# A change to a kernel

A Trainium2 kernel in raw Bass. Each change is traced through the code before it is run; then its result is given, and at the end why.

## The inputs

From the reference program:

~~~python
D_MODEL = 1024
BATCH = 1
SEQ = 512
DEPTH = 2
HEAD_DIM = 64
ROPE_THETA = 10000.0
EPS = 1e-6
N_MIXERS = 2
DIL_GROUPS = ((128, 1), (512, 4), (2048, 16))
N_DIL_GROUPS = len(DIL_GROUPS)
DIL_HEADS = D_MODEL // HEAD_DIM
DIL_WIDTH = DIL_HEADS * HEAD_DIM
DIL_IN = 3 * N_DIL_GROUPS * DIL_WIDTH + DIL_WIDTH
DIFF_HEADS = D_MODEL // HEAD_DIM // 2
DIFF_QK_DIM = HEAD_DIM
DIFF_V_DIM = 2 * HEAD_DIM
DIFF_WIDTH = DIFF_HEADS * DIFF_V_DIM
DIFF_QK_WIDTH = 2 * DIFF_HEADS * DIFF_QK_DIM
DIFF_IN = 2 * DIFF_QK_WIDTH + 2 * DIFF_WIDTH
Q_BLOCK = 128
N_DIL_LAYERS = (DEPTH + 1) // 2
N_DIFF_LAYERS = DEPTH // 2
MEM_LEN = 256
MIX_WIDTH = D_MODEL
ML_HEADS = 4
ML_WIDTH = MIX_WIDTH // 2
ML_HD = ML_WIDTH // ML_HEADS
ML_CHUNK = 64
RG_WIDTH = MIX_WIDTH - ML_WIDTH
RG_BLOCKS = 4
RG_BW = RG_WIDTH // RG_BLOCKS
RG_CONV = 4
RG_C = 8.0
IN_COLS = 4 * ML_WIDTH + 2 * ML_HEADS + 2 * RG_WIDTH
SW_HEADS = 16
SW_KV_HEADS = 4
SW_HD = D_MODEL // SW_HEADS
SW_WINDOW = 128
X_HEADS = 4
def setup_inputs(seed=0):
    out = dict(first_inputs(seed))
    for name, value in second_inputs(seed + 1).items():
        if name != "x":
            out[name + "_2"] = value
    return out
def setup_inputs(seed=0):
    import zlib
    import numpy as np
    out = dict(_drawn_inputs(seed))
    spreads = {}
    factors = {'diff_lambda_q2': 3.062,
     'diff_lambda_k2': 8.0,
     'ev_conv_b_2': 3.679,
     'ev_rg_ba_2': 8.0,
     'ev_rg_bx_2': 8.0,
     'od_sinks_2': 3.437,
     'g_mix_post_2': 4.487,
     'g_x_pre_2': 4.908,
     'g_x_post_2': 4.224,
     'g_mem_2': 3.17,
     'g_ff_pre_2': 4.633,
     'g_ff_post_2': 4.893}
    for name, (base, spread) in spreads.items():
        noise = np.random.default_rng([zlib.crc32(name.encode()), seed]).standard_normal(out[name].shape)
        drawn = base * np.exp(spread * noise) if base else spread * noise
        out[name] = __import__('jax').numpy.asarray(drawn.astype(out[name].dtype))
    for name, factor in factors.items():
        out[name] = (out[name] * factor).astype(out[name].dtype)
    return out
~~~

## The kernel

This version passes the check below. Parts that the changes do not touch are left out, as marked.

~~~python
import math
from contextlib import ExitStack
import numpy as np
import concourse.bass as bass
from concourse import mybir
F32 = mybir.dt.float32
F32R = mybir.dt.float32r
BF16 = mybir.dt.bfloat16
I32 = mybir.dt.int32
ALU = mybir.AluOpType
ACT = mybir.ActivationFunctionType
AX = mybir.AxisListType.X
S = 512
# ... lines 14 to 24 left out
D_RING, G_RING = 5, 4
# ... lines 26 to 32 left out
    at = 0
# ... lines 34 to 39 left out
NCOLS = _cols()
# ... lines 41 to 43 left out
BASE = {}
_at = 0
for _n, _c in PHASE_TILES:
    BASE[_n] = _at
    _at += _c
N_TILES = _at
N_D = BASE["dil_out"]
GAINS_POST = {"dil": 0, "diff": 1, "ev": 2, "sw": 3, "x0": 4, "x1": 5, "ff0": 6, "ff1": 7}
def build(nc, x, mem, positions, tiles, cols, post, consts, masks, maskd_in, rgw, out, upto="all"):
    ctx = ExitStack()
    with ctx:
        def sb(name, shape, dt=F32):
            return ctx.enter_context(nc.sbuf_tensor(name, shape, dt))
        def sem(name):
            return ctx.enter_context(nc.semaphore(name))
        H = sb("H", [P, TT, D])
        F = sb("F", [P, KT, S])
        uh = sb("uh", [P, KT, S], F32R)
        ul = sb("ul", [P, KT, S], F32R)
# ... lines 63 to 69 left out
        pos = sb("pos", [P, S], I32)
        colv = sb("colv", [P, NCOLS])
# ... lines 72 to 78 left out
        hid_sb = sb("hid_sb", [P, 2, 2, 4, S], F32R)
# ... lines 80 to 86 left out
        PS = ctx.enter_context(nc.psum_tensor("PS", [P, 8, 512], F32))
# ... lines 88 to 90 left out
        Tps = PS[:, TB0:TB0 + 2, :].rearrange("p b n -> p (b n)")
        loaded = [[sem(f"half_tile_loaded_{s}_{h}") for h in range(2)] for s in range(2)]
        hi_ready = sem("hi_ready")
# ... lines 94 to 100 stand in the diff
        mem_in = sem("mem_in")
        out_done = sem("out_done")
        keys_mirrored = [sem("keys_mirrored_0"), sem("keys_mirrored_1")]
# ... lines 104 to 116 left out
        xn_ready = sem("xn_ready")
        tr_ready = sem("tr_ready")
        uh_ready = sem("uh_ready")
        u_ready = sem("u_ready")
# ... lines 121 to 140 left out
        head_done = sem("head_done")
# ... lines 142 to 148 left out
        class Count:
            def __init__(self):
                self.n = {}
            def get(self, key):
                return self.n.get(key, 0)
            def add(self, key, k=1):
                self.n[key] = self.n.get(key, 0) + k
# ... lines 156 to 159 left out
        n_tiles = N_TILES if upto == "all" else BASE[upto] + dict(PHASE_TILES)[upto]
        def slot_of(n):
            return n % D_RING if n < N_D else (n - N_D) % G_RING
        def w_of(part, slot):
            if slot == G_RING:
                return w5[:, int(part is wl), :]
            return part[:, slot, :]
# ... lines 167 to 172 stand in the diff
        def draw(a): return wk(512 * (a % 2))
        def swp(a): return wk(15360 + 512 * (a % 2))
        def dq(p, g): return wk(1024 + 512 * (3 * p + g))
# ... lines 176 to 217 left out
        def sraw(a): return wk(512 * (a % 2))
# ... lines 219 to 222 left out
        def sq_(t): return wk(3072 + 512 * t)
# ... lines 224 to 247 left out
        dspare, spare = stat[:, 124:125], stat[:, 125:126]
# ... lines 249 to 259 left out
        PLAIN, MOVED, MOVED_MEM = [0, 1, 2, 3, 4, 5, 6, 7], [0, 1, 7, 2, 3, 4, 5, 6], [0, 1, 7, 2, 5, 6, 3, 4]
# ... lines 261 to 268 left out
        def early(heads):
            first = [(0, t, k) for k in range(heads) for t in range(3)] + [(0, 3, k) for k in range(heads)]
            return first + [(0, t, k) for k in range(heads, 7) for t in range(TT)]
# ... lines 272 to 288 left out
        def _(sp):
            def load(n, s, again=True):
                src = tiles[n] if isinstance(n, int) else tiles[bass.ds(n, 1)].rearrange("a p n -> (a p) n")
                for h in range(2):
                    hc = slice(512 * h, 512 * h + 512)
# ... lines 294 to 303 stand in the diff
            sp.dma_start(maskn[:, :], masks).then_inc(masks_in, 16)
            sp.dma_start(maskd[:, :], maskd_in.bitcast(BF16)).then_inc(masks_in, 16)
            sp.dma_start(pos[:, :], positions.partition_broadcast(P)).then_inc(masks_in, 16)
            sp.dma_start(rgw_sb[:, :, :], rgw).then_inc(masks_in, 16)
            def swap_halves(src, a, evac):
                sp.wait_ge(lin_evac, evac)
                for at in range(0, P, 32):
                    to = at ^ 32
                    sp.dma_start(swp(a)[to:to + 32, :], src[at:at + 32, :]).then_inc(halves_swapped[a % 2], 16)
            for n in range(2, 5):
                load(n, n % 2)
            with sp.Fori(0, HP) as i:
                for j in range(10):
                    load(i * 10 + (j + 5), (j + 5) % 2)
                    if j < 6:
                        swap_halves(draw(j), j, i * 10 + (j + 1))
            for n in range(N_D + 5, BASE["diff"] + 5):
                load(n, n % 2)
            with sp.Fori(0, HP) as i:
                for j in range(4):
                    n = i * 4 + (BASE["diff"] + j + 5)
                    load(n, (BASE["diff"] + j + 5) % 2)
                    if j < 2:
                        swap_halves(fraw(j), j, i * 4 + (LIN["diff"] + j + 1))
            def loads(first, end):
                with sp.Fori(0, (end - first) // 2) as i:
                    for s in range(2):
                        load(i * 2 + (first + s), (first + s) % 2)
                if (end - first) % 2:
                    load(end - 1, (end - 1) % 2)
# ... lines 334 to 346 stand in the diff
                loads(BASE["diff_out"] + 5, n_tiles)
# ... lines 348 to 361 stand in the diff
            def rests(first, end):
                turns = (end - first) // G_RING
                if turns:
                    with pool.Fori(0, turns) as i:
                        for j in range(G_RING):
# ... lines 367 to 378 stand in the diff
        @block.tensor
        def _(pe):
            c = Count()
            def three(out, hi_w, lo_w, hi_x, lo_x, start, stop, w_is_lhs=True):
                for m, (w, v) in enumerate(((hi_w, hi_x), (hi_w, lo_x), (lo_w, hi_x))):
# ... lines 384 to 396 stand in the diff
                    if leaves and k < KT - 1:
                        last.then_inc(rows_read, 1)
                last.then_inc(tile_used, 1)
            def norm_transposes(nt):
                for t in range(nt):
                    pe.wait_ge(xn_ready, c.add("xn"))
# ... lines 403 to 407 left out
            def half_transposes(half, banks=PLAIN):
                for t in range(2):
                    pe.wait_ge(xn_ready, c.add("xn"))
# ... lines 411 to 416 left out
            def half_tiles(n, half, u0, banks, parts=[(m, 0, KT) for m in range(4)]):
                cs = slice(256 * half, 256 * half + 256)
                for m, k0, k1 in parts:
                    slot = slot_of(n + m)
                    for k in range(k0, k1):
                        if half == 0 and k % 4 == 0:
                            pe.wait_ge(lo_ready, (n + m) * 2 + k // 4 + 1)
                        if m == 0:
                            pe.wait_ge(u_ready, u0 + max(k, 2) + 1)
                        ks = slice(k * P, (k + 1) * P)
                        last = three(PS[:, banks[m], cs], w_of(wh, slot)[:, ks], w_of(wl, slot)[:, ks],
# ... lines 428 to 430 left out
            def first_tiles(n, u0, taken=y_copied, evacuated=None, banks=PLAIN):
                half_tiles(n, 0, u0, banks, [(0, 0, KT), (1, 0, KT), (2, 0, KT), (3, 0, 4)])
                pe.wait_ge(taken, c.get("out") if evacuated is None else evacuated)
# ... lines 434 to 451 left out
            def tok_block(n, slot0, K, banks, u0=None, free=None, rows=None, t0=0):
                xh, xl = rows or (uh, ul)
                for j in range(K // 2):
                    slot = (slot0 + j) % G_RING
                    for t, b in enumerate(banks):
                        if free is not None and j == 0:
                            wait(pe, y_evac, free(t))
                        for kk in range(2):
# ... lines 460 to 462 left out
                            if u0 is not None and t == 0:
                                pe.wait_ge(u_ready, u0 + k + 1)
# ... lines 465 to 471 left out
            def last_tokens(n, piece, turn_rows, begun=0, order=FORTH):
# ... lines 473 to 482 left out
                for at, (t, j) in enumerate(((2, 0), (3, 0), (2, 1), (3, 1), (2, 2), (2, 3), (3, 2), (3, 3))):
# ... lines 484 to 487 left out
                    elif t == 3:
                        last.then_inc(tile_used, 1)
                return u0
            def begin(n, u0, pieces, banks=MOVED):
                for nb, t, k in pieces:
                    at = n + 4 * nb
                    slot, ts, ws = slot_of(at + k // 2), slice(t * P, (t + 1) * P), slice(k % 2 * 512, k % 2 * 512 + 512)
                    if nb or t in (0, 2):
                        pe.wait_ge(lo_ready, 2 * at + k + 1)
                        pe.wait_ge(u_ready, u0 + k + 1)
                    ins = three(PS[:, banks[4 * nb + t], :], w_of(wh, slot)[:, ws], w_of(wl, slot)[:, ws], uh[:, k, ts],
# ... lines 499 to 501 left out
                    elif nb == 0 and k == KT - 1:
                        ins.then_inc(bank_done, 1)
            def out_projection(name, begun=0, mem=False, free=None):
                c.add("out", 8)
                n = BASE[name]
                banks = out_banks(begun, mem)
                if not begun:
                    tok_block(n, slot_of(n), KT, [t for t in range(TT)], u0=8 * (c.add("u") - 1))
# ... lines 510 to 512 left out
                def piece(t, j):
                    slot, ts = slot_of(n + j), slice(t * P, (t + 1) * P)
                    for kk in range(2):
                        k, ws = 2 * j + kk, slice(kk * 512, kk * 512 + 512)
                        last = three(PS[:, banks[4 + t], :], w_of(wh, slot)[:, ws], w_of(wl, slot)[:, ws], uh[:, k, ts],
                                     ul[:, k, ts], k == 0, k == KT - 1, w_is_lhs=False)
                    return last
                def turn_rows():
# ... lines 521 to 527 stand in the diff
                heads = [slice(0, 64), slice(64, 128)]
                parts = [(PS[:, banks[h], lo - (n - 1) * P:2 * P],
                          dq(ap, 0)[h64, n * P:hi], dk(ap, 0)[h64, lo:hi], True, True)
                         for h, h64 in enumerate(heads)]
                parts += [(PS[32 * r:32 * r + 32, banks[h], 128 + g * P:128 + g * P + hi // 4],
                           dq(ap, g)[h64, n * P + 32 * r:n * P + 32 * r + 32], dk(ap, g)[h64, r:hi:4], True, True)
                          for g in (1, 2) for r in range(4) for h, h64 in enumerate(heads)]
# ... lines 535 to 543 left out
            def dil_pv(A, ap):
# ... lines 545 to 547 left out
                heads = [slice(0, 64), slice(64, 128)]
                for n in range(TT):
                    for h, h64 in enumerate(heads):
# ... lines 551 to 553 left out
                for n in range(1, TT):
                    for h, h64 in enumerate(heads):
# ... lines 556 to 558 left out
                for g in (1, 2):
                    for r in range(4):
                        for h, h64 in enumerate(heads):
# ... lines 562 to 566 left out
            def dil_stage(L, A, par):
                ap = 1 - par
                for j in range(10):
                    if L is not None:
                        feature_tile(L * 10 + j, j % D_RING, j % 2, L * 10 + j,
                                     first_u=u_dil if isinstance(L, int) and L == 0 and j == 0 else None,
                                     leaves=isinstance(L, int) and L == 7 and j == 9)
# ... lines 574 to 583 left out
                    if L is not None and j >= 7:
                        a = j - 1
                        pe.wait_ge(lin_evac, L * 10 + (a + 1))
# ... lines 587 to 591 left out
            def dil_last(A, par):
# ... lines 593 to 595 left out
                pe.wait_ge(lin_evac, LIN["diff"])
# ... lines 597 to 624 left out
            def diff_transposes(A, p, u):
                if u == 3 and not (isinstance(A, int) and A in (0, 7)):
                    pe.wait_ge(head_done, A)
                transposes(A * 4 + (UNIT["diff"] + u), PS[:, TB0, :],
                           [fsm(u)[:, 0, m * P:(m + 1) * P] for m in range(u + 1)])
            def diff_values(A, p, u):
                pe.wait_ge(pt_ready, A * 4 + (UNIT["diff"] + u + 1))
# ... lines 632 to 636 left out
            def diff_outputs(A):
                pe.wait_ge(y_taken, A + 9)
                if isinstance(A, int) and A == 7:
                    pe.wait_ge(head_done, A)
# ... lines 641 to 648 left out
            def diff_stage(L, A, par):
                ap = 1 - par
                former = A is not None and not (isinstance(A, int) and A == 0)
                for j in range(4):
                    if isinstance(L, int) and L == 0:
                        if j == 0:
                            first_tiles(BASE["diff"], u_diff, banks=MOVED)
                    else:
                        feature_tile(L * 4 + (BASE["diff"] + j), (slot_of(BASE["diff"]) + j) % G_RING, j % 2,
                                     L * 4 + (LIN["diff"] + j), leaves=isinstance(L, int) and L == 7 and j == 3)
# ... lines 659 to 666 left out
                    if A is not None:
                        if j == 0:
                            if isinstance(A, int) and A == 0:
                                pe.wait_ge(lin_evac, LIN["diff"] + 4)
                            pe.wait_ge(aux_taken, A * 3 + (AUX["diff"] + 2))
                        diff_scores(A, ap, j)
                    if j == 3:
                        pe.wait_ge(lin_evac, L * 4 + (LIN["diff"] + 3))
# ... lines 675 to 677 left out
                    if former and j == 3:
                        pe.wait_ge(pt_ready, A * 4 + (UNIT["diff"] + 3))
                        diff_outputs(A - 1)
            def diff_last():
                n, u0 = BASE["diff_out"], 8 * (c.add("u") - 1)
                pe.wait_ge(lin_evac, LIN["ev"])
# ... lines 684 to 686 left out
                pe.wait_ge(aux_taken, AUX["ev"])
# ... lines 688 to 702 left out
                pe.wait_ge(max_ready, 7 * 4 + (UNIT["diff"] + 4))
# ... lines 704 to 724 left out
            def attend(name, units, between=None, tiles=None):
# ... lines 726 to 732 left out
                def unit_scores(n):
                    if "tile" in units[n]:
                        pe.wait_ge(lin_evac, units[n]["tile"])
# ... lines 736 to 762 left out
            if on("ev"):
# ... lines 764 to 768 left out
                        feature_tile(b + m, slot_of(b + m), m % 2, LIN["ev"] + m, leaves=m == 24)
# ... lines 770 to 776 left out
                def ml_scores(k):
                    h, n = k // 4, k % 4
                    pe.wait_ge(lin_evac, LIN["ev"] + 11 + 4 * h)
# ... lines 780 to 783 left out
                def ml_values(k):
                    h, n = k // 4, k % 4
                    pe.wait_ge(pt_ready, U + k + 1)
                    if n == 0:
                        pe.wait_ge(y_taken, 16 + h)
                        pe.wait_ge(aux_taken, AUX["ev"] + h + 1)
                    chain(PS[:, 6, n * P:(n + 1) * P], [(ev_(h)[:, m, :], ept(k)[:, m * P:(m + 1) * P])
                                                        for m in range(n + 1)]).then_inc(pv_done, 1)
                for m in range(25):
# ... lines 793 to 808 left out
                    if m >= 12 and m % 4 == 0:
                        h = m // 4 - 3
                        pe.wait_ge(lin_evac, LIN["ev"] + m)
                        wait(pe, aux_taken, AUX["ev"] + h)
# ... lines 813 to 823 left out
                n, u_out = BASE["ev_out"], 8 * (c.add("u") - 1)
                pe.wait_ge(lin_evac, LIN["ev"] + 25)
                begin(n, u_out, EV_EARLY[0:2], MOVED_MEM)
                pe.wait_ge(aux_taken, AUX["ev"] + 4)
# ... lines 828 to 841 left out
            if on("ev_out"):
                u_mem = out_projection("ev_out", 6, mem=True)
            def cross(l, u0):
                name = f"x{l}"
# ... lines 846 to 852 stand in the diff
                    tok_block(n, slot_of(n), KT, [2 + 2 * nb, 3 + 2 * nb], t0=2)
                    if nb == 0:
                        pe.wait_ge(lin_evac, L0 + 8)
# ... lines 856 to 864 left out
                def tiles(at):
                    for m in ((4, 5), (6,), (7,))[at]:
                        feature_tile(n + m, slot_of(n + m), m % 2, L0 + 8 + m)
                    if at == 0:
                        pe.wait_ge(lin_evac, L0 + 8 + 4)
# ... lines 870 to 880 left out
            def mlp(l, u0):
                name = f"ff{l}"
                b, s0 = BASE[name], slot_of(BASE[name])
# ... lines 884 to 898 left out
                def down_last(par):
                    n = b + 60
                    pe.wait_ge(hid_ready, f0 + 32)
                    def piece(t, at):
                        if t == 1 and at == 0:
                            pe.wait_ge(y_evac, y0 + 56)
                        slot, ts = slot_of(n + at), slice(t * P, (t + 1) * P)
# ... lines 906 to 934 left out
            if on("sw"):
                b = BASE["sw"]
                first_tiles(b, u_sw, taken=y_evac, evacuated=FF_Y0[0] + 64)
                for m in (4, 5):
                    feature_tile(b + m, slot_of(b + m), m % 2, LIN["sw"] + m)
                    a = m - 2
                    pe.wait_ge(lin_evac, LIN["sw"] + a + 1)
# ... lines 942 to 945 left out
                def quarter(n):
                    m, q = 6 + n // 4, n % 4
                    slot = slot_of(b + m)
                    if q % 2 == 0:
                        pe.wait_ge(lo_ready, 2 * (b + m) + q // 2 + 1)
                    if q == 0 and m > 6:
                        pe.wait_ge(lin_evac, LIN["sw"] + m)
# ... lines 953 to 978 left out
                def between(n):
                    if n < 22:
                        quarter(n + 2)
                        if n == -1:
                            pe.wait_ge(lin_evac, LIN["sw"] + 6)
                        return
                    if n == 22:
                        pe.wait_ge(lin_evac, LIN["sw"] + 12)
# ... lines 987 to 993 left out
        def _(act):
            c = Count()
            def split(n, slot, raw_slot, loads, ring, used=None):
                wait(act, tile_used, n + (1 - ring) if used is None else used)
                for h in range(2):
                    hc = slice(512 * h, 512 * h + 512)
                    act.wait_ge(loaded[raw_slot][h], loads * 16)
                    nc.scalar.activation(w_of(wh, slot)[:, hc], raw[:, raw_slot, hc], ACT.Copy).then_inc(hi_ready, 1)
# ... lines 1002 to 1014 left out
            def norm_squares(src, nt, first=False, waits=True):
                for t in range(nt) if isinstance(nt, int) else nt:
                    if first:
                        act.wait_ge(x_in[t], 16)
                    elif src is H and waits:
# ... lines 1020 to 1028 left out
            def half_hi(gain, half, banks=PLAIN):
                for k in range(KT):
                    if k % 4 < 2:
                        act.wait_ge(tr_ready, c.add("tr"))
                    else:
                        act.wait_ge(u_ready, c.get("u") + k - 1)
# ... lines 1035 to 1037 left out
            def split_input(k0, k1):
                for k in range(k0, k1):
                    nc.scalar.activation(uh[:, k, :], F[:, k, :], ACT.Copy).then_inc(uh_ready, 1)
            def split_read_rows(k0, k1):
                for k in range(k0, k1):
                    act.wait_ge(rows_read, c.get("rows") + k + 1)
# ... lines 1044 to 1083 left out
            def out_projection(name, gain, mem_of=None, begun=0, again=False, rows=2):
# ... lines 1085 to 1098 left out
                for t in range(TT):
                    if t < 3:
                        act.wait_ge(bank_done, c.add("bank"))
# ... lines 1102 to 1106 left out
                def square(t):
                    if t == (3 if mem_of is None else MEM_FORTH[3]):
                        act.wait_ge(tile_used, b + 8)
                    else:
                        act.wait_ge(bank_done, c.add("bank"))
# ... lines 1112 to 1125 left out
            def pt(U, dst, src):
                act.wait_ge(pt_psum, U + 1)
                wait(act, pv_done, U - 1)
                nc.scalar.activation(dst, src, ACT.Copy).then_inc(pt_ready, 1)
            def gate_tile(n, dst, dexp, bank, used_gate, scale=1.0):
                act.wait_ge(tile_used, n + 1)
                wait(act, gate_ready, used_gate)
                nc.scalar.activation(dst, PS[:, bank, :], ACT.Copy, scale=scale)
                nc.scalar.activation(dexp, PS[:, bank, :], ACT.Tanh, scale=0.5)
                nc.scalar.drain().then_inc(lin_evac, 1)
            def take(n, dst, bank, bias=None, width=S):
                act.wait_ge(tile_used, n + 1)
                if bias is None:
# ... lines 1139 to 1145 stand in the diff
            norm_hi(("norm_pre", 0), TT)
            split(2, 2, 0, 2, D_RING)
            def setup():
# ... lines 1149 to 1161 left out
            def dil_stage(L, A, par):
                for j in range(10):
# ... lines 1164 to 1173 left out
                    elif j < 9:
# ... lines 1175 to 1215 left out
                exps(A * 4 + (UNIT["diff"] + u),
                     [(fsm(u)[:, m, 0:(u + 1) * P], negmax(u)[:, m:m + 1],
                       den(u)[:, 1:2] if m else fden(p)[:, u:u + 1]) for m in range(2)])
            def diff_pt(A, u):
                pt(A * 4 + (UNIT["diff"] + u), fpt(u)[:, 0:(u + 1) * P], PS[:, TB0, 0:(u + 1) * P])
            def diff_stage(L, A, par):
                ap = 1 - par
                former = A is not None and not (isinstance(A, int) and A == 0)
                for j in range(4):
# ... lines 1225 to 1228 left out
                    n = L * 4 + (BASE["diff"] + j)
                    first = isinstance(L, int) and L == 0
                    if not (first and j == 0):
                        split(n + 3, (slot_of(BASE["diff"]) + j + 3) % G_RING, (j + 3) % 2,
                              L * 2 + (BASE["diff"] // 2 + (j + 3) // 2 + 1), G_RING)
                    if isinstance(L, int) and L == 7 and j == 3:
                        act.wait_ge(head_done, 5)
                        split_read_rows(0, 2)
                    bank = MOVED[j] if first else j % 2
                    if j < 2:
                        act.wait_ge(aux_taken, L * 3 + (AUX["diff"] - 2 + j))
                        take(n, fraw(j), bank)
                    elif j == 2:
                        act.wait_ge(aux_ready, L + READY["diff"])
                        take(n, fvt, bank)
                    else:
                        gate_tile(n, fgraw, fgexp, bank, L + 8)
# ... lines 1246 to 1249 left out
                    if former and j == 1:
                        diff_squares(A - 1, par)
# ... lines 1252 to 1257 stand in the diff
                if last:
                    nc.scalar.activation(hroot, stat[:, 0:4], ACT.Sqrt, scale=1.0 / P, bias=col("eps"))
                    nc.scalar.activation(hnms, stat[:, 0:4], ACT.Identity, scale=-0.5 / P, bias=col("neps"))
                nc.scalar.drain().then_inc(head_sq, 1)
            def diff_last():
                b = BASE["diff_out"]
                diff_exps(6, 0, 3)
                split_input(2, 3)
                diff_exps(7, 1, 0)
                diff_pt(6, 3)
                split_input(3, 4)
# ... lines 1269 to 1272 left out
                split_input(4, 5)
                diff_exps(7, 1, 2)
                diff_pt(7, 1)
                act.wait_ge(head_done, 6)
                split_input(5, 6)
                diff_exps(7, 1, 3)
                diff_pt(7, 2)
                split_g(b + 4)
                nc.scalar.activation(spare, spare, ACT.Sqrt)
# ... lines 1282 to 1289 stand in the diff
            if on("diff"):
                diff_stage(0, None, 0)
# ... lines 1292 to 1301 left out
            if on("ev"):
                b = BASE["ev"]
                def ev_tile(m):
# ... lines 1305 to 1308 left out
                    elif m == 4:
                        take(b + m, gif, m % 2, bias=col("b_if"))
                    elif m < 9:
                        take(b + m, F[:, m - 1, :], m % 2)
                    elif m % 4 == 1:
                        take(b + m, eq(m // 4 - 2), m % 2)
                    elif m % 4 == 2:
                        take(b + m, ek(m // 4 - 2), m % 2)
                    elif m % 4 == 3:
                        wait(act, aux_ready, READY["ev"] + m // 4 - 2)
                        act.wait_ge(tile_used, b + m + 1)
                        nc.scalar.activation(evt, PS[:, m % 2, :], ACT.Copy, scale=0.5).then_inc(lin_evac, 1)
                    else:
                        act.wait_ge(tile_used, b + m + 1)
                        nc.scalar.activation(F[:, m // 4 - 3, :], PS[:, m % 2, :], ACT.Tanh, scale=0.5)\
                            .then_inc(lin_evac, 1)
                def ml_exps(k):
                    h, n = k // 4, k % 4
                    wait(act, pt_psum, UNIT["ev"] + k - 2)
# ... lines 1328 to 1335 left out
                def head_hi(p0, p1):
                    for p in range(p0, p1):
                        act.wait_ge(rows_read, c.get("rows") + min(p + 1, KT - 1))
# ... lines 1339 to 1404 left out
            def cross(l):
# ... lines 1406 to 1412 left out
                for t in range(TT):
                    norm_squares(H, [t], waits=False)
# ... lines 1415 to 1490 left out
            if on("sw"):
# ... lines 1492 to 1498 left out
                def ex(k):
                    w = P if k % 4 == 0 else 2 * P
                    act.wait_ge(max_ready, UNIT["sw"] + k + 1)
# ... lines 1502 to 1507 left out
                def split_heads(k):
                    heads = {20: (0, 1), 21: (1, 3), 22: (3, 4), 23: (4, 5), 26: (5, 6), 30: (6, 7)}.get(k)
                    if heads is None:
                        return
                    act.wait_ge(y_taken, Y0["sw"] + heads[1])
                    for h in range(*heads):
                        act.wait_ge(rows_read, c.get("rows") + h + 1)
# ... lines 1515 to 1539 left out
        def _(dve):
# ... lines 1541 to 1567 left out
            def norm_row(src, t, n_rms, at=0):
                dve.wait_ge(rms_ready, n_rms)
                inverse(inv[:, t:t + 1], rms[:, t:t + 1], nms[:, t:t + 1], cor[:, t:t + 1])
                v.tensor_scalar(xn[:, at + t, :], src[:, t, :], inv[:, t:t + 1], None, ALU.mult).then_inc(xn_ready, 1)
# ... lines 1572 to 1574 left out
            def norm_lo(gain, nt=TT):
                for k in range(KT):
                    dve.wait_ge(uh_ready, c.add("uh"))
                    v.scalar_tensor_tensor(ul[:, k, 0:nt * P], PS[:, k, 0:nt * P], col(gain[0], gain[1] + k),
                                           uh[:, k, 0:nt * P].bitcast(F32), ALU.mult, ALU.subtract)\
                        .then_inc(u_ready, 1)
            def half_lo(gain, half, banks=PLAIN):
                for k in range(KT):
                    dve.wait_ge(uh_ready, c.add("uh"))
                    cs = slice(256 * half, 256 * half + 256)
                    v.scalar_tensor_tensor(ul[:, k, cs], half_ps(half, k, banks), col(gain[0], gain[1] + k),
                                           uh[:, k, cs].bitcast(F32), ALU.mult, ALU.subtract).then_inc(u_ready, 1)
# ... lines 1587 to 1632 left out
            def split_lo(k0, k1):
                for k in range(k0, k1):
                    dve.wait_ge(uh_ready, c.add("uh"))
                    v.tensor_tensor(ul[:, k, :], F[:, k, :], uh[:, k, :].bitcast(F32), ALU.subtract)\
                        .then_inc(u_ready, 1)
            def bring(t, n_rms, again=False):
# ... lines 1639 to 1641 left out
                one = slice(t, t + 1)
                inverse(yinv[:, one], yrms[:, one], ynms[:, one], ycor[:, one])
                v.scalar_tensor_tensor(H[:, t, :], Y[:, t, :], yinv[:, one], H[:, t, :], ALU.mult, ALU.add)\
                    .then_inc(h_tile, 1)
            def out_projection(gain, mem_of=None, again=False, begun=False, rows=2):
                banks = out_banks(begun, mem_of is not None)
                if not begun:
                    split_lo(rows, KT)
# ... lines 1650 to 1652 left out
                c.add("bank", 6)
                def scaled(t, nb=1):
                    dve.wait_ge(y_squared, c.add("ysq"))
                    cols = slice(nb * 512, nb * 512 + 512)
                    v.tensor_tensor(Y[:, t, cols], PS[:, banks[4 * nb + t], :], gB[:, cols], ALU.mult)\
# ... lines 1658 to 1668 left out
                for sm, ps, mask, scale, out, start in parts:
                    v.tensor_tensor_reduce(sm, ps, mask, -scale, start, ALU.add, ALU.min, out)
                v.drain().then_inc(max_ready, 1)
# ... lines 1672 to 1684 stand in the diff
                def plain(x):
                    return x.rearrange("p (n i r) -> p n i r", n=TT, r=4) if by_residue else x
                dve.wait_ge(lin_evac, n_lin)
# ... lines 1688 to 1691 left out
                v.tensor_tensor(placed(dst), plain(swp(a)), plain(sinT), ALU.mult)
                step()
                v.tensor_tensor(dst, tmp, dst, ALU.subtract)
                v.drain().then_inc(aux_taken, 1)
            def silu(dst, g, e, n):
# ... lines 1697 to 1703 stand in the diff
            step()
            v.tensor_tensor(tmp16[:, 0:4], tmp16[:, 4:8], col("lam", 0, 4), ALU.max)
            v.tensor_scalar(hba, col("ba", 0, 4), 0.5, None, ALU.mult)
# ... lines 1707 to 1712 left out
            def setup():
# ... lines 1714 to 1718 left out
                v.tensor_scalar(nc8, tmp16[:, 0:4], 8.0, None, ALU.mult)
                v.tensor_scalar(neglam, neglam, -LAMBDA_INIT, None, ALU.add)
# ... lines 1721 to 1726 stand in the diff
                         by_residue=a % 2 == 0)
                else:
                    dve.wait_ge(aux_ready, L * 3 + (a - 5))
                    v.tensor_copy(dv(par, a - 6).rearrange("p t n -> p (t n)"), PS[:, XB, :]).then_inc(aux_taken, 1)
            def dil_result(A, ap):
                dve.wait_ge(pv_done, A * 4 + 4)
                dst = F[:, A, :] if isinstance(A, int) else \
                    F[:, bass.ds(A, 1), :].rearrange("p a n -> p (a n)")
                v.tensor_tensor(dst.rearrange("p (n i r) -> p n r i", n=TT, r=4),
# ... lines 1736 to 1814 left out
            def diff_result(A, p):
                dve.wait_ge(head_tr, A + 1)
                dst = F[:, A, :] if isinstance(A, int) else \
                    F[:, bass.ds(A, 1), :].rearrange("p a n -> p (a n)")
                v.scalar_tensor_tensor(dst, PS[:, TB0, :], subcol, fgate(p), ALU.mult, ALU.mult)
                v.drain().then_inc(head_done, 1)
# ... lines 1821 to 1825 left out
            def diff_weights(A, p, u):
                w = (u + 1) * P
                dve.wait_ge(exp_ready, A * 4 + (UNIT["diff"] + u + 1))
# ... lines 1829 to 1909 left out
            if on("ev"):
# ... lines 1911 to 1916 left out
                def conv(q):
                    dve.wait_ge(lin_evac, L0 + q + 1)
# ... lines 1919 to 1925 left out
                def gelu(q):
                    dve.wait_ge(lin_evac, L0 + 6 + q)
# ... lines 1928 to 1953 left out
                def ml_rows():
                    dve.wait_ge(lin_evac, L0 + 5)
# ... lines 1956 to 1998 left out
                def ml_values_in(h):
                    dve.wait_ge(aux_ready, READY["ev"] + h + 1)
                    v.tensor_copy(ev_(h).rearrange("p t n -> p (t n)"), PS[:, 7, :]).then_inc(aux_taken, 1)
                def ml_result(h):
                    dve.wait_ge(pv_done, UNIT["ev"] + 4 * h + 4)
                    v.scalar_tensor_tensor(F[:, h, :], F[:, h, :], 1.0, PS[:, 6, :], ALU.add, ALU.mult)
                    v.drain().then_inc(y_taken, 1)
                def head_lo(p0, p1):
                    for p in range(p0, p1):
                        dve.wait_ge(uh_ready, c.add("uh"))
                        v.tensor_tensor(ul[:, p, :], F[:, EV_HEADS[p], :], uh[:, p, :].bitcast(F32), ALU.subtract)\
                            .then_inc(u_ready, 1)
# ... lines 2011 to 2078 left out
            def cross(l):
# ... lines 2080 to 2082 left out
                for nb in range(2):
                    for t in range(2):
                        if t == 0:
                            dve.wait_ge(bank_done, c.add("bank"))
# ... lines 2087 to 2096 left out
                def mx(k):
                    mask_max(UNIT[name] + k, [(xsm(k), PS[:, SB0 + k % 2, 0:MEM], maskn[:, 0:MEM], 1.0 / 16,
                                               negmax(k)[:, 0:1], BIG)], buffers=3)
                def result(k):
                    h, n = k // TT, k % TT
                    dve.wait_ge(pv_done, UNIT[name] + k + 1)
# ... lines 2103 to 2105 left out
                for k in range(16):
                    if k < 15:
                        mx(k + 1)
                    dve.wait_ge(exp_ready, UNIT[name] + k + 1)
# ... lines 2110 to 2122 left out
            def mlp(l):
# ... lines 2124 to 2172 left out
                else:
                    at = c.get("rms")
# ... lines 2175 to 2178 left out
                c.add("bank", 45)
# ... lines 2180 to 2183 left out
            if on("sw"):
                dve.wait_ge(act_step, 5)
                for a in range(5):
# ... lines 2187 to 2190 left out
                    else:
                        sw_cos(a)
                        sw_turn(skp(a) if a < 2 else sq_(a - 4), a)
                def mx(k):
                    w = P if k % 4 == 0 else 2 * P
                    s0 = 2 * (k // 4)
                    mask_max(UNIT["sw"] + k, [(ssm(k)[:, m, 0:w], PS[:, sw_bank(k) + m, 0:w], maskn[:, 768 - w:768],
                                               0.125, negmax(k)[:, m:m + 1], nsink[:, s0 + m:s0 + m + 1])
                                              for m in range(2)], buffers=3)
                def result(t):
# ... lines 2201 to 2208 stand in the diff
                    w = P if k % 4 == 0 else 2 * P
                    dve.wait_ge(exp_ready, UNIT["sw"] + k + 1)
                    v.tensor_tensor(rdn(k), den(k), sinkx(k), ALU.add)
                    step()
                    v.reciprocal(rdn(k), rdn(k))
                    step()
# ... lines 2215 to 2227 stand in the diff
                v.drain()
                split_lo(7, KT)
# ... lines 2230 to 2235 left out
def tile_list():
    out = []
    def feat(w, at, dup=None):
# ... lines 2239 to 2241 left out
    def toks(w, rows=range(4)):
        for nb in range(2):
            for j in rows:
# ... lines 2245 to 2299 left out
def lay_out(a):
# ... lines 2301 to 2314 left out
    cols = np.zeros((P, NCOLS), np.float32)
# ... lines 2316 to 2356 left out
    at = 4 * (p % 32) + p // 32
# ... lines 2358 to 2377 left out
~~~

## The check

Each version is built for the chip and then run in the instruction-level simulator with its race detector on. The run must end, and the outputs must be finite and agree with the reference within bounds. A version can fail by a data race, a semaphore race, a deadlock, NaN or inf, wrong values, a read of memory that it has not written, or a refusal by the build. The simulator fills memory that was never written with NaN and refuses most reads of bytes that still belong to an earlier tile.

## Change 1, to the kernel above

~~~diff
--- before.py
+++ after.py
@@ -94,7 +94,9 @@
         lo_ready = sem("lo_ready")
         tile_used = sem("tile_used")
         lin_evac = sem("lin_evac")
+        cols_in = sem("cols_in")
         consts_in = sem("consts_in")
+        root_table = sem("root_table")
         masks_in = sem("masks_in")
         x_in = [sem(f"x_in_{t}") for t in range(TT)]
         gain_in = sem("gain_in")
@@ -167,6 +169,7 @@
         UNIT = {"dil": 0, "diff": 32, "ev": 64, "x0": 80, "sw": 96, "x1": 128}
         AUX = {"dil": 0, "diff": 72, "ev": 96, "sw": 100}
         READY = {"dil": 0, "diff": 24, "ev": 32, "sw": 36}
+        ROWS = {"diff": 4, "ev": 8, "sw": 22}
         LIN = {"dil": 0, "diff": 80, "ev": 112, "x0": 137, "sw": 153, "x1": 165}
         def wk(at, n=512):
             return work[:, at:at + n]
@@ -294,10 +297,10 @@
                     if again:
                         sp.wait_ge(lo_ready, n * 2 + (h - 3))
                     sp.dma_start(raw[:, s, hc], src[:, hc]).then_inc(loaded[s][h], 16)
-            sp.dma_start(colv[:, :], cols).then_inc(consts_in, 16)
+            sp.dma_start(colv[:, :], cols).then_inc(cols_in, 16)
             for t in range(TT):
                 sp.dma_start(H[:, t, :], x[t * P:(t + 1) * P, :]).then_inc(x_in[t], 16)
-                if t == 0:
+                if t == 1:
                     sp.dma_start(cst[:, :], consts).then_inc(consts_in, 16)
             for s in range(2):
                 load(s, s, again=False)
@@ -334,13 +337,15 @@
             if on("sw"):
                 loads(BASE["diff_out"] + 5, BASE["sw"] + 5)
                 for m in range(12):
+                    if m >= 6:
+                        swap_halves(sraw(m), m, LIN["sw"] + m + 1)
                     load(BASE["sw"] + m + 5, (BASE["sw"] + m + 5) % 2)
                     if m in (2, 3):
                         sp.wait_ge(aux_taken, AUX["sw"] + m - 1)
                         for at in (0, 64):
                             sp.dma_start(skm(m - 2)[64 - at:128 - at, :], skp(m - 2)[at:at + 64, :])\
                                 .then_inc(keys_mirrored[m - 2], 16)
-                    else:
+                    elif m < 6:
                         swap_halves(sraw(m), m, LIN["sw"] + m + 1)
                 loads(BASE["sw"] + 17, n_tiles)
             else:
@@ -348,14 +353,17 @@
             sp.wait_ge(out_done, 16 * TT)
         @block.gpsimd
         def _(pool):
-            def rest(n, slot, s, weights=None):
+            def rest(n, slot, s, weights=None, rows=None):
                 for h in range(2):
                     hc = slice(512 * h, 512 * h + 512)
                     pool.wait_ge(hi_ready, n * 2 + (h + 1))
                     if weights is not None and h == 0:
                         pool.wait_ge(probs_ready, weights)
+                    if rows is not None and h == 0:
+                        pool.wait_ge(xn_ready, rows)
                     nc.gpsimd.tensor_tensor(w_of(wl, slot)[:, hc], raw[:, s, hc], w_of(wh, slot)[:, hc].bitcast(F32),
                                             ALU.subtract).then_inc(lo_ready, 1)
+            pool.wait_ge(xn_ready, 4)
             with pool.Fori(0, N_D // D_TILES) as i:
                 for j in range(D_TILES):
                     rest(i * D_TILES + j, j % D_RING, j % 2)
@@ -367,12 +375,22 @@
                             rest(i * G_RING + (first + j), slot_of(first + j), (first + j) % 2)
                 for n in range(first + turns * G_RING, end):
                     rest(n, slot_of(n), n % 2)
+            def one(n, **waits):
+                rest(n, slot_of(n), n % 2, **waits)
             if on("sw"):
+                rests(N_D, BASE["diff"])
+                one(BASE["diff"], rows=ROWS["diff"] + 2)
+                rests(BASE["diff"] + 1, BASE["ev"])
+                one(BASE["ev"], rows=ROWS["ev"] + 2)
+                rests(BASE["ev"] + 1, BASE["ev"] + 15)
+                for m in range(15, 25):
+                    one(BASE["ev"] + m, weights=UNIT["ev"] + m - 14)
+                rests(BASE["ev_out"], BASE["sw"])
+                one(BASE["sw"], rows=ROWS["sw"] + 2)
                 in_units = BASE["sw"] + 9
-                rests(N_D, in_units)
+                rests(BASE["sw"] + 1, in_units)
                 for t in range(7):
-                    n = in_units + t
-                    rest(n, slot_of(n), n % 2, weights=UNIT["sw"] + 4 * t + 4)
+                    one(in_units + t, weights=UNIT["sw"] + 4 * t + 4)
                 rests(in_units + 7, n_tiles)
             else:
                 rests(N_D, n_tiles)
@@ -384,13 +402,13 @@
                     a, b = (w, v) if w_is_lhs else (v, w)
                     last = nc.tensor.matmul(out, a, b, start=start and m == 0, stop=stop and m == 2)
                 return last
-            def feature_tile(n, slot, bank, lin, width=S, first_u=None, taken=lin_evac, leaves=False, at=0):
+            def feature_tile(n, slot, bank, lin, width=S, first_u=None, lead=0, taken=lin_evac, leaves=False, at=0):
                 wait(pe, taken, lin - 1)
                 for k in range(KT):
                     if k % 4 == 0:
                         pe.wait_ge(lo_ready, n * 2 + (k // 4 + 1))
                     if first_u is not None:
-                        pe.wait_ge(u_ready, first_u + max(k, 2) + 1)
+                        pe.wait_ge(u_ready, first_u + max(k, lead) + 1)
                     ks = slice(k * P, (k + 1) * P)
                     last = three(PS[:, bank, 0:width], w_of(wh, slot)[:, ks], w_of(wl, slot)[:, ks],
                                  uh[:, k, at:at + width], ul[:, k, at:at + width], k == 0, k == KT - 1)
@@ -521,7 +539,7 @@
                     pe.wait_ge(y_copied, c.get("out") - 4)
                     return half_transposes(1, mem_banks(banks)) if mem else half_transposes(0, banks)
                 return last_tokens(n, piece, turn_rows, begun, MEM_FORTH if mem else FORTH)
-            pe.wait_ge(consts_in, 32)
+            pe.wait_ge(consts_in, 16)
             u_dil = norm_transposes(TT)
             def dil_scores(A, ap, n, banks=(SB0, SB1), ahead=1):
                 lo, hi = max(n - 1, 0) * P, (n + 1) * P
@@ -846,7 +864,7 @@
                 b, L0 = BASE[name], LIN[name]
                 for m in range(8):
                     feature_tile(b + m, slot_of(b + m), m % 2, L0 + m, width=MEM, at=MEM,
-                                 first_u=u0 if m == 0 else None)
+                                 first_u=u0 if m == 0 else None, lead=2)
                 pe.wait_ge(y_copied, c.get("out"))
                 for nb in range(2):
                     n = b + 8 + 4 * nb
@@ -1139,7 +1157,9 @@
                     nc.scalar.activation(dst, PS[:, bank, 0:width], ACT.Copy).then_inc(lin_evac, 1)
                 else:
                     nc.scalar.activation(dst, PS[:, bank, 0:width], ACT.Identity, bias=bias).then_inc(lin_evac, 1)
-            act.wait_ge(consts_in, 32)
+            act.wait_ge(root_table, 1)
+            nc.scalar.activation(spare, spare, ACT.Sqrt)
+            act.wait_ge(cols_in, 16)
             norm_squares(H, TT, first=True)
             for n in range(2):
                 split(n, n, n % 2, n // 2 + 1, D_RING)
@@ -1252,6 +1272,9 @@
             def diff_squares(A, p, last=False):
                 act.wait_ge(pv_done, A * 4 + (UNIT["diff"] + 4))
                 for t in range(TT):
+                    if last and t == 2:
+                        act.wait_ge(head_done, 7)
+                        split_input(6, 7)
                     nc.scalar.activation(fsq, PS[:, fo_bank(p), t * P:(t + 1) * P], ACT.Square, scale=frden(p)[:, t:t + 1],
                                          accum_out=stat[:, t:t + 1])
                     nc.scalar.drain()
@@ -1282,8 +1305,6 @@
                 diff_pt(7, 3)
                 split_g(b + 5)
                 diff_squares(7, 1, last=True)
-                act.wait_ge(head_done, 7)
-                split_input(6, 7)
                 split_g(b + 6)
                 act.wait_ge(head_done, 8)
                 split_input(7, KT)
@@ -1672,13 +1693,17 @@
             def sw_cos(m):
                 dve.wait_ge(lin_evac, LIN["sw"] + m + 1)
                 v.tensor_tensor(stmp, sraw(m), scos, ALU.mult)
-            def sw_turn(dst, m):
+            def sw_sin(dst, m):
                 n_swap = 32 + m // 2 + 1 - (m > 3)
                 dve.wait_ge(halves_swapped[m % 2], n_swap * 64)
                 v.tensor_tensor(dst, swp(m), ssin, ALU.mult)
                 step()
+            def sw_turned(dst):
                 v.tensor_tensor(dst, stmp, dst, ALU.subtract)
                 v.drain().then_inc(aux_taken, 1)
+            def sw_turn(dst, m):
+                sw_sin(dst, m)
+                sw_turned(dst)
             def turn(dst, src, a, n_lin, n_swap, tmp, by_residue=False, between=None):
                 def placed(x):
                     return x.rearrange("p (n r i) -> p n i r", n=TT, r=4) if by_residue else x
@@ -1697,7 +1722,8 @@
                 dve.wait_ge(lin_evac, n)
                 v.scalar_tensor_tensor(dst, e, 1.0, g, ALU.add, ALU.mult)
                 v.drain().then_inc(gate_ready, 1)
-            dve.wait_ge(consts_in, 32)
+            v.memset(spare, 1.0).then_inc(root_table, 1)
+            dve.wait_ge(cols_in, 16)
             v.tensor_tensor(lqk[:, 0:1], col("lq", 0), col("lq", 1), ALU.mult)
             v.tensor_tensor(lqk[:, 1:2], col("lq", 2), col("lq", 3), ALU.mult)
             v.tensor_scalar(tmp16[:, 4:8], col("lam", 0, 4), -1.0, None, ALU.mult)
@@ -1721,6 +1747,7 @@
                 step()
             norm_rows(H)
             norm_lo(("norm_pre", 0))
+            dve.wait_ge(consts_in, 16)
             def dil_consume(L, a, par):
                 if a < 6:
                     turn((dk if a % 2 else dq)(par, a // 2), draw(a), a, L * 10 + (a + 1), L * 3 + (a // 2 + 1), dtmp,
@@ -2201,8 +2228,8 @@
                     dve.wait_ge(pv_done, UNIT["sw"] + 4 * t + 4)
                     v.tensor_copy(F[:, t, :], PS[:, OB, :]).then_inc(y_taken, 1)
                 sw_cos(5)
+                mx(0)
                 sw_turn(sq_(1), 5)
-                mx(0)
                 for k in range(32):
                     if k < 31:
                         mx(k + 1)
@@ -2215,13 +2242,15 @@
                     for m in range(2):
                         v.tensor_scalar(ssm(k)[:, m, 0:w], ssm(k)[:, m, 0:w], rdn(k)[:, m:m + 1], None, ALU.mult)
                     v.drain().then_inc(probs_ready, 1)
+                    if k % 4 == 2 and k <= 22:
+                        sw_cos(6 + k // 4)
+                    if k % 4 == 3 and k <= 23:
+                        sw_sin(sq_(2 + k // 4), 6 + k // 4)
                     if k % 4 == 0 and 4 <= k <= 24:
-                        sw_cos(5 + k // 4)
+                        sw_turned(sq_(1 + k // 4))
                     if k >= 4 and k % 4 == 1:
                         result(k // 4 - 1)
-                    if k % 4 == 1 and 5 <= k <= 25:
-                        sw_turn(sq_(1 + k // 4), 5 + k // 4)
-                    heads = {21: (0, 1), 22: (1, 2), 23: (2, 3), 26: (3, 4), 27: (4, 5), 28: (5, 6), 30: (6, 7)}.get(k)
+                    heads = {21: (0, 1), 22: (1, 2), 23: (2, 3), 26: (3, 4), 27: (4, 5), 28: (5, 6), 31: (6, 7)}.get(k)
                     if heads is not None:
                         split_lo(*heads)
                 result(7)
~~~

### Trace

1. The hunks in order, without judgement.
   - Semaphores `cols_in` and `root_table` are new, and so is the table `ROWS`.
   - SP: `colv` now counts on `cols_in`. `cst` alone counts on `consts_in`, and it moves after x tile 1. In sw, for m >= 6, `swap_halves` comes before the load.
   - Pool: `rest` takes `rows`. An initial `xn_ready` 4 wait is added. Gates appear on the first tiles of diff, ev and sw, and on ev tiles 15 to 24.
   - PE: `feature_tile` uses `lead=0`, and cross passes 2. PE waits `consts_in` 16.
   - ACT: an early Sqrt on `spare`, then `cols_in`. `split_input(6, 7)` moves into the last `diff_squares`.
   - DVE: memset of `spare`, `cols_in`, and a later `consts_in`. The sw turn is split in two, `mx(0)` comes earlier, and head 6's low part moves from k=30 to k=31.

2. Constants. `cols_in` gets one DMA, so 16 is full completion, and `consts_in` also gets exactly one. With one DMA per semaphore, no partial counts mix. The printed DVE reads after the first wait use `col(...)`, which is `colv`. `norm_lo` also uses `col`. `dve.wait_ge(consts_in, 16)` stands before `dil_consume`. PE waits 16 before the transposes. ACT's norm uses `col("eps")`-style columns, covered by `cols_in`. Any ACT read of `cst` in lines 1149 to 1161 is left out, but `norm_hi` follows the PE transposes, so it is ordered after `consts_in`.

3. Early Sqrt. `v.memset(spare, 1.0).then_inc(root_table, 1)` is followed by `act.wait_ge(root_table, 1)` and then the in-place Sqrt. The bytes are written and ordered, and sqrt(1) is finite. Column 125 is apart from `stat[:, 0:4]`. The older initialisation of `spare`, needed by the later Sqrt in `diff_last`, is not printed. A second unsynchronised DVE write to it would be a race, but none can be seen.

4. Does `pool.wait_ge(xn_ready, 4)` close a cycle? xn 1 to 4 need `rms_ready` from ACT squares, which need x, `colv` and, ahead of them on ACT, the `root_table` increment of DVE's first memset. ACT splits 0 and 1 wait on `loaded` 16, and SP issues those loads with `again=False`. `norm_hi` needs PE transposes and no `lo_ready`. `load(2)` waits for lo 1, which follows xn 4. ACT's `split(2, ...)` comes after `norm_hi`. There is no loop.

5. `lead=0`. The first dil tile writes bank 0. At k=0 PE waits `u_ready` for first_u+1, which follows `norm_lo` k=0, and that read bank 0 itself after ACT's `uh_ready` for the same bank. So both readers of bank 0 are finished, and uh and ul row 0 are written. At k=1 row 1 is waited for. Tile 1 writes bank 1 only after k=7 was waited for. The narrower wait still covers the bank; cross keeps 2.

6. Row gates. Values are 4+2=6, 8+2=10 and 22+2=24. The count runs: dil 4, diff to 8, ev to 12, x0 with two memory rows to 18, ff0 to 22, sw to 26. Each gate asks for the first two rows of its own norm. Can those rows need the gated tile? Rows 0 and 1 need only the preceding projection's weights, whose `lo_ready` is earlier in Pool's order. ACT's split of gated tile+2 would need a load held by the gate, but the ring wait `n - 3` on `tile_used` places it at (3, 2) of the last block, on PE after pieces for rows 0 and 1. The exact ACT order is in left out lines.

7. Range coverage: N_D to diff, diff, diff+1 to ev, ev, ev+1 to ev+15, ev+15 to ev+25, ev_out to sw, sw, sw+1 to sw+9, seven, the rest. LIN gives ev 25 tiles (137-112), so nothing is skipped. The dynamic loop steps by 4, so slot and parity stay fixed.

8. Ev gates. Tile 15 wants probs 65 (unit 0), tile 20 wants 70 (unit 5), tile 24 wants 74 (unit 9). Head 0 scores need `LIN["ev"] + 11`, and head h starts at m=11+4h. If unit k runs near m=k+12, ACT's split of m+3 needs lo of m+1, hence unit m-14, two iterations old. Head 2 (units 8 to 11) starts at m=19, so unit 9 precedes tile 24. The precise interleave is in left out lines; the printed anchors leave slack.

9. Sw SP order. m=6: swap waits `LIN+7`, then load sw+11 waits lo of tile 9, gated by probs 4 (k=3). DVE's `sw_sin` for m=6 is at k=3, after that k's `probs_ready`, and swap 6 no longer stands behind load 11. m=7: swap follows load 11, wanted at k=7. m=11: swap follows load 15, which needs lo 13, gated by probs 20 (k=19), and sin 11 is at k=23. Swap target `n_swap` for m=6 is 35, unchanged. No tile m needs load m+5, so delaying loads for evacuations makes no cycle.

10. DVE turns. k=2: cos 6. k=3: sin into `sq_(2)`. k=4: turned `sq_(1+1)`. k=22, 23, 24: cos 11, sin `sq_(7)`, turned `sq_(7)`. Indices agree. `stmp` is rewritten at k=6, after the drain of k=4. `swp(m)` and `sraw(m)` are reused only after the take of m, which must follow `aux_taken` of m-2; that still increments after both reads. Unit 8 wants `sq_(2)`, ready at k=4 instead of 5.

11. Can cos 6 at k=2 hang? `quarter(3)` is in `between(1)`, and `quarter(4)` in `between(2)` waits `LIN+7` itself. So ACT's take cannot depend on PE work past there. By k=2 DVE has done `mx(3)` and probs of unit 2. For m=11 the same holds: `between(22)` waits `LIN+12`.

12. `mx(0)` before `sw_turn(sq_(1), 5)`. Unit 0 uses q tile m=4 only. Would PE wait for the turn of m=5 before scores 0? `between(-1)` waits `lin_evac` LIN+6, which is evacuation, not the turn. The aux wait of `unit_scores` is left out; this is the chief unseen risk.

13. Head 6 low at k=31: ACT's high part at 30 needs `result(6)`, at k=29. DVE k=31 needs only exp of unit 31. `split_lo(7)` still follows, so `u_ready` order holds.

14. `split_input(6, 7)` within the squares: the new `wait_ge(head_done, 7)` is met by DVE's result of head 6, which does not wait for the squares of head 7. The order of `uh_ready` is kept.

15. Weighing. No printed line gives a fault. The riskiest new access is the first matmul into PSUM bank 0 under `lead=0`, closed by `pe.wait_ge(u_ready, first_u + max(k, lead) + 1)`. The remaining doubt is a deadlock over unit 0's unseen aux wait or the ev gates. The forecast is a pass.

Verdict before the run: it passes the check (chance of passing: 78 in 100).

### Result

The version passed the check.

## Why change 1 passed

A near version failed with a data race:

~~~text
PsumBankConflict: PSUM bank conflict (core 0): PE WRITE(PS) and the earlier Activation READ(PS) both use PSUM bank 0, partitions 0-31, and nothing orders them: the earlier instruction is Activation instruction #954 and engine PE is only synchronized with Activation instructions through #952.
Prior Instruction I-15299 : ACT Activation wait:S[u_ready]>=65 out=[dt.float32r@uh_set+1280:[[4096, 128], [1, 256]]] in=[dt.float32@PS_set+256:[[4096, 128], [1, 256]], 0, dt.float32@colv_set+50:[[136, 128], [1, 1]], 0] func=ActivationFunctionType.Identity  update:S[uh_ready]++1
[cut]
~~~

From that version to this one:

~~~diff
--- before.py
+++ after.py
@@ -403,5 +403,5 @@
                     last = nc.tensor.matmul(out, a, b, start=start and m == 0, stop=stop and m == 2)
                 return last
-            def feature_tile(n, slot, bank, lin, width=S, first_u=None, taken=lin_evac, leaves=False, at=0):
+            def feature_tile(n, slot, bank, lin, width=S, first_u=None, lead=0, taken=lin_evac, leaves=False, at=0):
                 wait(pe, taken, lin - 1)
                 for k in range(KT):
@@ -409,5 +409,5 @@
                         pe.wait_ge(lo_ready, n * 2 + (k // 4 + 1))
                     if first_u is not None:
-                        pe.wait_ge(u_ready, first_u + k + 1)
+                        pe.wait_ge(u_ready, first_u + max(k, lead) + 1)
                     ks = slice(k * P, (k + 1) * P)
                     last = three(PS[:, bank, 0:width], w_of(wh, slot)[:, ks], w_of(wl, slot)[:, ks],
@@ -865,5 +865,5 @@
                 for m in range(8):
                     feature_tile(b + m, slot_of(b + m), m % 2, L0 + m, width=MEM, at=MEM,
-                                 first_u=u0 if m == 0 else None)
+                                 first_u=u0 if m == 0 else None, lead=2)
                 pe.wait_ge(y_copied, c.get("out"))
                 for nb in range(2):
~~~

The place that could most easily have broken is the first matmul of `cross`, after the default wait of `feature_tile` went from row 2 to row k. In `norm_lo` row k stands alone in bank k, so a first tile in bank 0 needs only row 0 consumed, and `lead=0` is enough for dil. The memory half before `cross` is packed otherwise. The message shows ACT writing `uh_set+1280`, which is row 2 at column 256 (2·512+256), from `PS_set+256`, still bank 0.

That read is released by `u_ready>=65`. `half_hi` waits `c.get("u") + k - 1` for k=2, so the count before the group is 64. In the near version PE's first wait, `first_u + k + 1`, is also 65 at k=0. One increment therefore released both the ACT read and the PE write, with PE ordered only through #952 and the read being #954.

With `lead=2` the wait is 67, the increment of `half_lo` for row 2. It follows that row's `uh_ready`, so both ACT and DVE are done with row 2 in bank 0. Tile 1 uses bank 1 only after tile 0 waited for all eight rows.

The deciding rule comes from the message and the PSUM page: two engines may not touch one bank and quadrant at once, even at different columns.

On a chip. No chip run of this version is shown, and a pass in the simulator leaves that open.

The trace in hindsight. The forecast was right. Step 5 decided it, but only in part: it proved bank 0 free for dil, then dismissed the other caller with "cross keeps 2", never saying that row 2 of the memory half lies in bank 0. The result settles, for the simulator, the doubts over the aux wait of `unit_scores` (step 12), the ev gates (step 8), the ACT order around the row gates (step 6) and another write to `spare` (step 3). Those four steps rested on left-out lines.

To carry over. When a wait on rows is narrowed in a helper with several callers, find for each caller the last row still read from the PSUM bank that the first matmul overwrites; a half-width layout can put row 2 in bank 0.
